# A change to a kernel

A Trainium2 kernel in Tile. Each change is traced through the code before it is run; then its result is given, and at the end why.

## The inputs

From the reference program:

~~~python
D_MODEL = 1024
BATCH = 1
SEQ = 1024
DEPTH = 1
CHUNK = 64
Q_BLOCK = 128
PLE_DIM = 256
GDN_HEADS = 4
GDN_DK = 128
GDN_DV = 128
GDN_CONV = 4
MLA_HEADS = 4
MLA_NOPE = 128
MLA_ROPE = 64
MLA_V = 128
MLA_Q_LORA = 384
MLA_KV_LORA = 256
ROPE_THETA = 10000.0
D_FF = 2816
FFN_CONV = 3
ALPHA = (2.0 * DEPTH) ** 0.25
BETA = (8.0 * DEPTH) ** -0.25
NORM_EPS = 1e-6
GDN_QK = GDN_HEADS * GDN_DK
GDN_VW = GDN_HEADS * GDN_DV
D_IN = 2 * GDN_QK + 2 * GDN_VW + 2 * GDN_HEADS + MLA_Q_LORA + MLA_KV_LORA + MLA_ROPE
D_MIX = GDN_VW + MLA_HEADS * MLA_V
kernel_name = "hybrid_gdn_mla_convffn_deepnorm"
_drawn_inputs = setup_inputs
def setup_inputs(seed: int = 0) -> dict:
    key = jax.random.key(seed)
    ks = jax.random.split(key, 24)
    f32 = jnp.float32
    L = DEPTH
    def nrm(k, shape, scale):
        return jax.random.normal(k, shape, f32) * scale
    dt = jnp.exp(jax.random.uniform(ks[5], (L, GDN_HEADS), f32, math.log(1e-3), math.log(1e-1)))
    return {
        "x": nrm(ks[0], (BATCH, SEQ, D_MODEL), 1.0),
        "p": nrm(ks[1], (L, BATCH, SEQ, PLE_DIM), 1.0),
        "w_in": nrm(ks[2], (L, D_MODEL, D_IN), D_MODEL ** -0.5),
        "gdn_conv_w": nrm(ks[3], (L, GDN_CONV, 2 * GDN_QK + GDN_VW), GDN_CONV ** -0.5),
        "gdn_a_log": jnp.log(jax.random.uniform(ks[4], (L, GDN_HEADS), f32, 1.0, 16.0)),
        "gdn_dt_bias": dt + jnp.log(-jnp.expm1(-dt)),
        "gdn_norm_g": 1.0 + nrm(ks[6], (L, GDN_DV), 0.02),
        "mla_q_norm_g": 1.0 + nrm(ks[7], (L, MLA_Q_LORA), 0.02),
        "mla_w_q_up": nrm(ks[8], (L, MLA_Q_LORA, MLA_HEADS * (MLA_NOPE + MLA_ROPE)), MLA_Q_LORA ** -0.5),
        "mla_kv_norm_g": 1.0 + nrm(ks[9], (L, MLA_KV_LORA), 0.02),
        "mla_w_kv_up": nrm(ks[10], (L, MLA_KV_LORA, MLA_HEADS * (MLA_NOPE + MLA_V)), MLA_KV_LORA ** -0.5),
        "w_out": nrm(ks[11], (L, D_MIX, D_MODEL), BETA * D_MIX ** -0.5),
        "ln1_g": 1.0 + nrm(ks[12], (L, D_MODEL), 0.02),
        "ln1_b": nrm(ks[13], (L, D_MODEL), 0.02),
        "ffn_w_up": nrm(ks[14], (L, D_MODEL, 2 * D_FF), D_MODEL ** -0.5),
        "ffn_conv_w": nrm(ks[15], (L, FFN_CONV, 2 * D_FF), FFN_CONV ** -0.5),
        "ffn_conv_b": nrm(ks[16], (L, 2 * D_FF), 0.01),
        "ffn_w_down": nrm(ks[17], (L, D_FF, D_MODEL), BETA * D_FF ** -0.5),
        "ple_w_gate": nrm(ks[18], (L, D_MODEL, D_MODEL), D_MODEL ** -0.5),
        "ple_b_gate": nrm(ks[19], (L, D_MODEL), 0.01),
        "ple_w_proj": nrm(ks[20], (L, PLE_DIM, D_MODEL), BETA * PLE_DIM ** -0.5),
        "ln2_g": 1.0 + nrm(ks[21], (L, D_MODEL), 0.02),
        "ln2_b": nrm(ks[22], (L, D_MODEL), 0.02),
    }
def setup_inputs(seed=0):
    import zlib
    import numpy as np
    out = dict(_drawn_inputs(seed))
    spreads = {}
    factors = {'gdn_a_log': 2.87,
     'gdn_norm_g': 39.16,
     'mla_q_norm_g': 8.0,
     'mla_kv_norm_g': 8.0,
     'ln1_g': 2.844,
     'ln1_b': 2.722,
     'ffn_conv_b': 8.0,
     'ple_b_gate': 200.0,
     'ln2_g': 20.707,
     'ln2_b': 21.331}
    for name, (base, spread) in spreads.items():
        noise = np.random.default_rng([zlib.crc32(name.encode()), seed]).standard_normal(out[name].shape)
        drawn = base * np.exp(spread * noise) if base else spread * noise
        out[name] = __import__('jax').numpy.asarray(drawn.astype(out[name].dtype))
    for name, factor in factors.items():
        out[name] = (out[name] * factor).astype(out[name].dtype)
    return out
~~~

## The kernel

This version passes the check below. Parts that the changes do not touch are left out, as marked.

~~~python
from contextlib import ExitStack
import numpy as np
import concourse.bass as bass
import concourse.tile as tile
from concourse import mybir
from concourse._compat import with_exitstack
F32 = mybir.dt.float32
F32R = mybir.dt.float32r
I32 = mybir.dt.int32
AF = mybir.ActivationFunctionType
ALU = mybir.AluOpType
AX = mybir.AxisListType
P = 128
SEQ = 1024
D = 1024
NH = 4
NTB = SEQ // P
NKT = D // P
D_FF = 2816
NFT = D_FF // P
O_Z = 1536
O_A = 2048
O_CQ = 2056
O_CKV = 2440
O_KR = 2696
ALPHA = 2.0 ** 0.25
EPS = 1e-6
BIG = 2.0 ** 100
SCALE = 192.0 ** -0.5
GROUP = 2
def _constants():
    i = np.arange(P)
    ident = np.eye(P, dtype=np.float32)
    utri = (i[:, None] <= i[None, :]).astype(np.float32)
    trist = (i[:, None] > i[None, :]).astype(np.float32)
    mask = np.where(i[None, :] <= i[:, None], 0.0, -BIG).astype(np.float32)
    ones = np.ones((P, P), np.float32)
    mats = np.concatenate([ident, utri, trist, ones, mask], axis=1)
    inv = (10000.0 ** (-np.arange(0, 64, 2, dtype=np.float64) / 64.0)).astype(np.float32)
    ang = np.arange(SEQ, dtype=np.float32)[None, :] * inv[:, None]
    cos = np.cos(ang.astype(np.float64)).astype(np.float32)
    sin = np.sin(ang.astype(np.float64)).astype(np.float32)
    rope = np.stack([np.tile(cos, (4, 1)), np.tile(sin, (4, 1))])
    return np.ascontiguousarray(mats), np.ascontiguousarray(rope)
@with_exitstack
def hybrid_block_kernel(
    ctx: ExitStack,
    tc: tile.TileContext,
    x, p, w_in, gdn_conv_w, gdn_a_log, gdn_dt_bias, gdn_norm_g, mla_q_norm_g, mla_w_q_up,
    mla_kv_norm_g, mla_w_kv_up, w_out, ln1_g, ln1_b, ffn_w_up, ffn_conv_w, ffn_conv_b,
    ffn_w_down, ple_w_gate, ple_b_gate, ple_w_proj, ln2_g, ln2_b, c_mats, c_rope, out,
):
    nc = tc.nc
    xf, pf, of = x[0], p[0, 0], out[0]
    cpool = ctx.enter_context(tc.tile_pool(name="cpool", bufs=1))
    sb = ctx.enter_context(tc.tile_pool(name="sb", bufs=1))
    tiny = ctx.enter_context(tc.tile_pool(name="tiny", bufs=2))
    psum = ctx.enter_context(tc.tile_pool(name="psum", bufs=2, space=bass.MemoryType.PSUM))
    BUFS = {"s": 46, "gt": 14, "gp": 10, "raw": 3, "whi": 3, "wlo": 3}
    def sbuf(tag, shape, name, dt=F32):
        return sb.tile(shape, dt, tag=tag, bufs=BUFS[tag], name=name)
    def S(name, shape=None, dt=F32):
        return sbuf("s", shape or [P, 512], name, dt)
    def SR(name, shape=None):
        return S(name, shape, F32R)
    def H(name, shape=None, dt=F32):
        return sbuf("gt", shape or [P, 512], name, dt)
    def HR(name, shape=None):
        return H(name, shape, F32R)
    def A(name):
        return psum.tile([P, 1024], F32, tag="A", name=name)
    def B(name, shape=None):
        return psum.tile(shape or [P, 512], F32, tag="B", name=name)
    def G(name, shape=None):
        return psum.tile(shape or [P, 512], F32, tag="G", name=name)
    def T(name, n, dt=F32):
        return tiny.tile([P, n], dt, tag=name, name=name)
    def f32(ap):
        return ap.bitcast(F32)
    def split_w(src, shape, name):
        raw = sbuf("raw", shape, f"{name}_raw")
        if not isinstance(src, (list, tuple)):
            src = [(raw, src)]
        else:
            src = [(f(raw), s) for f, s in src]
        for d, s in src:
            nc.sync.dma_start(out=d, in_=s)
        hi = sbuf("whi", shape, f"{name}_hi", F32R)
        lo = sbuf("wlo", shape, f"{name}_lo", F32R)
        nc.scalar.copy(hi, raw)
        nc.vector.tensor_sub(lo, raw, f32(hi))
        return hi, lo
    def split(hi, lo, src):
        nc.scalar.copy(hi, src)
        nc.vector.tensor_sub(lo, src, f32(hi))
    def mm3(outs, nk, w_hi, w_lo, r_hi, r_lo):
        for i, o in enumerate(outs):
            for w, r, n in ((w_hi, r_hi, 0), (w_lo, r_hi, 1), (w_hi, r_lo, 2)):
                for k in range(nk):
                    nc.tensor.matmul(o, w(k), r(k, i), start=n == 0 and k == 0, stop=n == 2 and k == nk - 1)
    def rsqrt(y, v, n):
        t = T(f"rs_t{n}", n, I32)
        a = T(f"rs_a{n}", n)
        nc.vector.tensor_single_scalar(t, v.bitcast(I32), 1, op=ALU.logical_shift_right)
        nc.vector.tensor_scalar(y.bitcast(I32), t, -1.0, float(0x5F3759DF), op0=ALU.mult, op1=ALU.add)
        for _ in range(3):
            nc.vector.tensor_mul(a, v, y)
            nc.vector.scalar_tensor_tensor(a, a, -0.5, y, op0=ALU.mult, op1=ALU.mult)
            nc.vector.scalar_tensor_tensor(y, a, 1.5, y, op0=ALU.add, op1=ALU.mult)
    mats = cpool.tile([P, 5, P], F32, name="mats")
    nc.sync.dma_start(out=mats, in_=c_mats.rearrange("p (m c) -> p m c", c=P))
    ident, utri, trist, ones = (mats[:, i] for i in range(4))
    matr = cpool.tile([P, 3, P], F32R, name="matr")
    nc.vector.tensor_copy(matr[:, 0], ident)
    nc.vector.tensor_copy(matr[:, 1], utri)
    nc.vector.tensor_copy(matr[:, 2], mats[:, 4])
    identr, utrir, maskr = (matr[:, i] for i in range(3))
    gab = cpool.tile([P, 8], F32, name="gab")
    nc.gpsimd.dma_start(out=gab[:, 0:4], in_=gdn_dt_bias.partition_broadcast(P).rearrange("p o h -> p (o h)"))
    nc.gpsimd.dma_start(out=gab[:, 4:8], in_=gdn_a_log.partition_broadcast(P).rearrange("p o h -> p (o h)"))
    junk = cpool.tile([P, P], F32, name="junk")
    eps_t = cpool.tile([P, 1], F32, name="eps_t")
    nc.vector.memset(eps_t, EPS)
    xh = [[None, None] for _ in range(NKT)]
    xl = [[None, None] for _ in range(NKT)]
    xr = []
    for t in range(NTB):
        y = sbuf("gp", [P, 1024], f"xr{t}")
        nc.sync.dma_start(out=y, in_=xf[t * P:(t + 1) * P])
        xr.append(y)
    for hf in range(2):
        for k in range(NKT):
            ps = (B, G)[k % 2](f"xT{hf}{k}")
            for t in range(4):
                nc.tensor.transpose(ps[:, t * P:(t + 1) * P], xr[hf * 4 + t][:, k * P:(k + 1) * P], ident)
            xh[k][hf], xl[k][hf] = SR(f"xh{k}{hf}"), SR(f"xl{k}{hf}")
            split(xh[k][hf], xl[k][hf], ps)
    w_in_v = w_in[0].rearrange("(k p) f -> p k f", p=P)
    def project(name, cols, m=P):
        src = []
        at = 0
        for c0, n in cols:
            src.append((lambda raw, at=at, n=n: raw[:, :, at:at + n], w_in_v[:, :, c0:c0 + n]))
            at += n
        hi, lo = split_w(src, [P, NKT, m], name)
        ps = A(name)
        mm3([ps[0:m, 0:512], ps[0:m, 512:1024]], NKT, lambda k: hi[:, k], lambda k: lo[:, k],
            lambda k, i: xh[k][i], lambda k, i: xl[k][i])
        return ps
    def conv_taps(dst, ps, taps, width):
        for i in range(1, width):
            for hf in range(2):
                lo_t = i if hf == 0 else 0
                d = dst[hf][:, lo_t:512]
                s = ps[:, hf * 512 + lo_t - i:hf * 512 + 512 - i]
                nc.vector.scalar_tensor_tensor(d, s, taps[i], d, op0=ALU.mult, op1=ALU.add)
# ... lines 157 to 163 left out
    vec1 = cpool.tile([P, 54], F32, name="vec1")
    nc.vector.tensor_copy(vec1, pv)
    ps = project("w_rab", [(O_KR, 64), (O_A, 8)], 72)
    krr = [S("krr0", [64, 512]), S("krr1", [64, 512])]
    abT = [S("abT0", [8, 512]), S("abT1", [8, 512])]
    for hf in range(2):
# ... lines 170 to 175 left out
    gs = cpool.tile([P, 8, NTB, NH], F32, name="gs")
    beta, nbe, egc, erev, etot, rq, g_t, tmp32 = (gs[:, i] for i in range(8))
# ... lines 178 to 201 left out
    g_hi = cpool.tile([P, NTB, NH], F32R, name="g_hi")
    g_lo = cpool.tile([P, NTB, NH], F32R, name="g_lo")
# ... lines 204 to 217 left out
    def qkv_tile(f, name):
        ps = project(name, [(f * P, P)])
        y = [S(f"{name}_0"), S(f"{name}_1")]
        taps = [vec1[:, (3 - i) * 12 + f:(3 - i) * 12 + f + 1] for i in range(4)]
        for hf in range(2):
            nc.scalar.activation(y[hf], ps[:, hf * 512:hf * 512 + 512], AF.Identity, scale=taps[0])
        conv_taps(y, ps, taps, 4)
        for hf in range(2):
            nc.scalar.activation(y[hf], y[hf], AF.Silu)
        return y
    def heads(ap):
        return ap.rearrange("p (h c) -> p h c", c=P)
    def bc(col):
        return col.unsqueeze(2).broadcast_to([P, NH, P])
    def sumsq(dst, ps):
        for h in range(NH):
            nc.scalar.activation(junk, ps[:, h * P:(h + 1) * P], AF.Square, accum_out=dst[:, h:h + 1])
# ... lines 235 to 259 left out
        hf, c = t // 4, slice((t % 4) * P, (t % 4 + 1) * P)
        ps = G(f"kt_ps{t}")
        for h in range(NH):
            nc.tensor.transpose(ps[:, hs[h]], kt[h][hf][:, c], ident)
        ss, rk = T("k_ss", NH), T("k_rk", NH)
# ... lines 265 to 268 left out
        nc.vector.tensor_tensor(heads(kn), heads(ps), bc(rk), op=ALU.mult)
# ... lines 270 to 310 left out
    def inverse(t, PS):
# ... lines 312 to 344 left out
        nc.vector.tensor_copy(u[0:64, :, 64:128], pu2)
        nc.gpsimd.memset(u[32:64, :, 0:32], 0.0)
        nc.gpsimd.memset(u[96:128, :, 64:96], 0.0)
        nc.gpsimd.memset(u[64:128, :, 0:64], 0.0)
        yield
    for t in range(0, NTB, 2):
        for _ in zip(inverse(t, B), inverse(t + 1, G)):
            pass
# ... lines 353 to 358 left out
        ps = project(f"z{h}", [(O_Z + h * P, P)])
        for hf in range(2):
# ... lines 361 to 365 left out
    def load_chunk(name, a, t):
        y = H(f"{name}{t}")
        nc.sync.dma_start(out=heads(y), in_=qv_v[a, :, :, t * P:(t + 1) * P])
        return y
    def before(t):
        kk = kl[t][:, 0]
# ... lines 372 to 375 left out
        for h in range(NH):
            nc.tensor.matmul(qk[:, hs[h]], kk[:, hs[h]], qc[:, hs[h]], start=True, stop=True)
        nc.vector.tensor_mul(et, qk, et)
        qp = B(f"qt_ps{t}")
        for h in range(NH):
            nc.tensor.transpose(qp[:, hs[h]], qc[:, hs[h]], ident)
        ss, rr = T("q_ss", NH), T("q_rr", NH)
        sumsq(ss, qp)
        nc.vector.tensor_scalar_add(ss, ss, EPS)
        rsqrt(rr, ss, NH)
        nc.vector.tensor_scalar_mul(rq[:, t], rr, P ** -0.5)
        vc = load_chunk("vc", 0, t)
        vp = B(f"v_ps{t}")
        for h in range(NH):
            nc.tensor.transpose(vp[:, hs[h]], vc[:, hs[h]], ident)
        r = H(f"r{t}")
        nc.vector.tensor_tensor(heads(r), heads(vp), bc(beta[:, t]), op=ALU.mult)
        kd = H(f"kdc{t}")
        nc.sync.dma_start(out=kd, in_=kd_d[t])
        return qc, et, r, kd
    def step(t, state, r, kd):
        kk, u = kl[t][:, 0], kl[t][:, 1]
        if state is not None:
# ... lines 399 to 401 left out
            for h in range(NH):
                nc.vector.scalar_tensor_tensor(r[:, hs[h]], ks[:, hs[h]], nbe[:, t, h:h + 1], r[:, hs[h]], op0=ALU.mult, op1=ALU.add)
        vnp = G(f"vn_ps{t}")
        for h in range(NH):
            nc.tensor.matmul(vnp[:, hs[h]], u[:, hs[h]], r[:, hs[h]], start=True, stop=True)
        vn = H(f"vn{t}")
        nc.scalar.copy(vn, vnp)
        if t == NTB - 1:
            return vn, None
        sps = G(f"s_ps{t}")
        for h in range(NH):
            nc.tensor.matmul(sps[:, hs[h]], kd[:, hs[h]], vn[:, hs[h]], start=True, stop=True)
        new = H(f"state{t}")
        if state is None:
            nc.vector.tensor_copy(new, sps)
        else:
            for h in range(NH):
                nc.vector.scalar_tensor_tensor(new[:, hs[h]], state[:, hs[h]], etot[:, t, h:h + 1], sps[:, hs[h]], op0=ALU.mult, op1=ALU.add)
        return vn, new
    def after(t, state, qc, et, vn):
        o = H(f"o{t}")
        if state is not None:
# ... lines 424 to 426 left out
            for h in range(NH):
                nc.scalar.mul(o[:, hs[h]], o1[:, hs[h]], egc[:, t, h:h + 1])
        o2 = G(f"o2_ps{t}")
        for h in range(NH):
            nc.tensor.matmul(o2[:, hs[h]], et[:, hs[h]], vn[:, hs[h]], start=True, stop=True)
        if state is not None:
            nc.vector.tensor_add(o, o2, o)
        else:
            nc.vector.tensor_copy(o, o2)
        ms, f1, f2 = T("o_ms", NH), T("o_f1", NH), T("o_f2", NH)
        sumsq(ms, o)
        nc.vector.tensor_mul(f1, ms, rq[:, t])
        nc.vector.scalar_tensor_tensor(f1, f1, 1.0 / P, rq[:, t], op0=ALU.mult, op1=ALU.mult)
        nc.vector.tensor_scalar_add(f1, f1, EPS)
        rsqrt(f2, f1, NH)
        nc.vector.tensor_mul(f2, f2, rq[:, t])
        nc.vector.tensor_tensor(heads(o), heads(o), bc(f2), op=ALU.mult)
        return o
    def mix_out(t, o):
        op = B(f"oT_ps{t}")
        for h in range(NH):
            nc.tensor.transpose(op[:, hs[h]], o[:, hs[h]], ident)
        zc = load_chunk("zc", 2, t)
        nc.vector.scalar_tensor_tensor(zc, op, vec1[:, 48:49], zc, op0=ALU.mult, op1=ALU.mult)
        nc.sync.dma_start(out=mix_d[t // 4, :, :, (t % 4) * P:(t % 4 + 1) * P], in_=heads(zc))
    ready, stepped, outs = {}, {}, {}
    states = [None]
    def scan(t):
        if t < NTB:
            qc, et, r, kd = ready.pop(t)
            vn, new = step(t, states[-1], r, kd)
            stepped[t] = (states[-1], qc, et, vn)
            states.append(new)
        if t - 1 in stepped:
            outs[t - 1] = after(t - 1, *stepped.pop(t - 1))
        if t + 2 < NTB:
            ready[t + 2] = before(t + 2)
        if t - 2 in outs:
            mix_out(t - 2, outs.pop(t - 2))
    ready[0], ready[1] = before(0), before(1)
    def compress(name, col, n):
        raws, tot = [], None
        for f in range(n):
            ps = project(f"{name}{f}", [(col + f * P, P)])
            raw, sq = [], []
            for hf in range(2):
                c = slice(hf * 512, hf * 512 + 512)
                y, q2 = S(f"{name}{f}_{hf}"), S(f"{name}q{f}_{hf}")
                nc.vector.tensor_copy(y, ps[:, c])
                nc.scalar.activation(q2, ps[:, c], AF.Square)
                if tot is not None:
                    nc.gpsimd.tensor_tensor(tot[hf], tot[hf], q2, op=ALU.add)
                raw.append(y)
                sq.append(q2)
            raws.append(raw)
            tot = tot or sq
            yield raws, tot
    def compress_norm(name, n, gcol, raws, tot):
        hi, lo = [[None, None] for _ in range(n)], [[None, None] for _ in range(n)]
        ssp = A(f"{name}_ss")
        for hf in range(2):
            ss = ssp[:, hf * 512:hf * 512 + 512]
            nc.tensor.matmul(ss, ones, tot[hf], start=True, stop=True)
            rs = tot[hf]
            nc.scalar.activation(rs, ss, AF.Sqrt, scale=1.0 / (n * P), bias=eps_t)
            nc.vector.reciprocal(rs, rs)
            for f in range(n):
                y = raws[f][hf]
                nc.vector.scalar_tensor_tensor(y, y, vec1[:, gcol + f:gcol + f + 1], rs, op0=ALU.mult, op1=ALU.mult)
                hi[f][hf], lo[f][hf] = SR(f"{name}h{f}_{hf}"), SR(f"{name}l{f}_{hf}")
                split(hi[f][hf], lo[f][hf], y)
        return hi, lo
    for got in compress("ckv", O_CKV, 2):
        pass
    scan(0)
    ckh, ckl = compress_norm("ckv", 2, 52, *got)
    for f, got in enumerate(compress("cq", O_CQ, 3)):
# ... lines 504 to 507 left out
    for hf in range(2):
        for lst, i in ((cos, 0), (sin, 1)):
            y = S(f"rope{i}{hf}")
            nc.sync.dma_start(out=y, in_=c_rope[i, :, hf * 512:hf * 512 + 512])
            lst.append(y)
    k_hh, k_ll = [], []
    for hf in range(2):
# ... lines 515 to 520 left out
        nc.vector.tensor_add(c1[32:64], c1[32:64], c2[32:64])
        hh, ll = SR(f"k_hh{hf}"), SR(f"k_ll{hf}", [64, 512])
        split(hh[0:64], ll, c1)
        nc.sync.dma_start(out=f32(hh[64:128]), in_=f32(hh[0:64]))
        k_hh.append(hh)
        k_ll.append(ll)
    wq_v = mla_w_q_up[0].rearrange("(k p) (h c) -> p k h c", p=P, c=192)
    rps = []
    for i in range(2):
        hi, lo = split_w([(lambda raw, k=k: raw[:, k].rearrange("p (h c) -> p h c", c=32), wq_v[:, k, :, 128 + 32 * i:160 + 32 * i]) for k in range(3)],
                         [P, 3, P], f"wqr{i}")
        ps = A(f"qr{i}")
        mm3([ps[:, 0:512], ps[:, 512:1024]], 3, lambda k: hi[:, k], lambda k: lo[:, k],
            lambda k, i_: cqh[k][i_], lambda k, i_: cql[k][i_])
        rps.append(ps)
    q_rot = [[None, None] for _ in range(NH)]
    for hf in range(2):
# ... lines 538 to 543 left out
        nc.vector.tensor_sub(m[0], m[0], m[1])
        nc.vector.tensor_add(m[2], m[2], m[3])
        for h in range(NH):
            q_rot[h][hf] = SR(f"q_rot{h}_{hf}")
        for i in range(2):
            hi, lo = SR(f"qrh{i}{hf}"), SR(f"qrl{i}{hf}")
            split(hi, lo, m[2 * i])
            for h in range(NH):
                nc.sync.dma_start(out=f32(q_rot[h][hf][32 * i:32 * i + 32]), in_=f32(hi[32 * h:32 * h + 32]))
                nc.sync.dma_start(out=f32(q_rot[h][hf][64 + 32 * i:96 + 32 * i]), in_=f32(lo[32 * h:32 * h + 32]))
    wkv_v = mla_w_kv_up[0].rearrange("(k p) (h c) -> p k h c", p=P, c=256)
    mm_d = tc.dram_tile([NH, P, 2, 512], F32, name="mm_d")
    values, keys, queries = {}, {}, {}
    def value_pair(h):
        wh, wl = split_w([(lambda raw, k=k: raw[:, k].rearrange("p (h c) -> p h c", c=P), wkv_v[:, k, h:h + 2, 128:256]) for k in range(2)],
                         [P, 2, 256], f"wv{h}")
        values[h // 2] = []
        for t2 in range(NTB // 2):
            if t2 % 2 == 0:
                pa = A(f"v_{h}_{t2}").rearrange("p (a b c) -> p a b c", b=2, c=256)
            ps = pa[:, t2 % 2]
            for tt in range(2):
                t = 2 * t2 + tt
                c = slice((t % 4) * P, (t % 4 + 1) * P)
                mm3([ps[:, tt]], 2, lambda k: ckh[k][t // 4][:, c], lambda k: ckl[k][t // 4][:, c],
                    lambda k, i: wh[:, k], lambda k, i: wl[:, k])
            v = sbuf("gp", [P, 2, 2, 256], f"v{h}_{t2}", F32R)
            split(v[:, 0], v[:, 1], ps)
            values[h // 2].append(v)
    def up(name, src, nk, chi, clo):
        hi, lo = split_w(src, [P, nk, P], f"w{name}")
        ps = A(name)
        mm3([ps[:, 0:512], ps[:, 512:1024]], nk, lambda k: hi[:, k], lambda k: lo[:, k],
            lambda k, i: chi[k][i], lambda k, i: clo[k][i])
        oh, ol = [], []
        for hf in range(2):
            a, b = SR(f"{name}h{hf}"), SR(f"{name}l{hf}")
            split(a, b, ps[:, hf * 512:hf * 512 + 512])
            oh.append(a)
            ol.append(b)
        return oh, ol
    def head_in(h):
        keys[h] = up(f"kn{h}", wkv_v[:, :, h, 0:128], 2, ckh, ckl)
        queries[h] = up(f"qn{h}", wq_v[:, :, h, 0:128], 3, cqh, cql)
    def scores(h, qq):
        (knh, knl), (qnh, qnl) = keys[h], queries[h]
        prob = []
        for qb in (2 * qq, 2 * qq + 1):
            nk = (qb + 1) * P
            qs = slice((qb % 4) * P, (qb % 4 + 1) * P)
            hf = qb // 4
            ps = A(f"s{h}_{qb}")
            for b in range((nk + 511) // 512):
                n = max(256, min(512, nk - 512 * b))
                o_ = ps[:, b * 512:b * 512 + n]
                nc.tensor.matmul(o_, qnh[hf][:, qs], knh[b][:, 0:n], start=True, stop=False)
# ... lines 600 to 602 left out
                nc.tensor.matmul(o_, q_rot[h][hf][0:64, qs], k_ll[b][:, 0:n], start=False, stop=True)
            nc.vector.memset(ps[0:64, nk - 64:nk], -3.0e38)
            mx = T("mx", 1)
            nc.vector.tensor_reduce(mx, ps[:, 0:nk], axis=AX.X, op=ALU.max)
            nc.vector.tensor_scalar_mul(mx, mx, -SCALE)
            sm, rinv = T("sm", 1), T("rinv", 1)
            y = sbuf("gp", [P, 1024], f"p{h}_{qb}")
            nc.scalar.activation(y[:, 0:nk], ps[:, 0:nk], AF.Exp, bias=mx, scale=SCALE, accum_out=sm)
            nc.vector.reciprocal(rinv, sm)
            nc.vector.tensor_scalar_mul(y[:, 0:nk], y[:, 0:nk], rinv)
            prob.append(y)
        return prob
    def attend(h, qq, prob):
        pts = []
        for j2 in range(qq + 1):
            pt = G(f"pt{h}_{qq}_{j2}", [P, 2, 256])
            for jj in range(2):
                j = 2 * j2 + jj
                for qi in range(2):
                    d = pt[:, jj, qi * P:(qi + 1) * P]
                    if j > 2 * qq + qi:
                        nc.vector.memset(d, 0.0)
                    else:
                        nc.tensor.transpose(d, prob[qi][:, j * P:(j + 1) * P], ident)
            a, b = HR(f"pth{h}_{qq}_{j2}", [P, 2, 256]), HR(f"ptl{h}_{qq}_{j2}", [P, 2, 256])
            split(a, b, pt)
            pts.append((a, b))
        v = values[h // 2]
        vs = slice((h % 2) * P, (h % 2 + 1) * P)
        ov = B(f"ov{h}_{qq}", [P, 256])
        mm3([ov], 2 * qq + 2, lambda j: v[j // 2][:, 0, j % 2, vs], lambda j: v[j // 2][:, 1, j % 2, vs],
            lambda j, i: pts[j // 2][0][:, j % 2], lambda j, i: pts[j // 2][1][:, j % 2])
        y = H(f"ovs{h}_{qq}", [P, 256])
        nc.scalar.copy(y, ov)
        nc.sync.dma_start(out=mm_d[h, :, qq // 2, (qq % 2) * 256:(qq % 2) * 256 + 256], in_=y)
    value_pair(0)
# ... lines 639 to 641 left out
    for h in range(NH):
        for qq in range(NTB // 2):
            prob = scores(h, qq)
            if h == 0:
# ... lines 646 to 648 left out
            todo = (h, qq, prob)
            if qq == 1 and h < NH - 1:
                if h % 2 == 1:
                    value_pair(h + 1)
                head_in(h + 1)
    attend(*todo)
    def broadcast_row(name, src):
        y = [S(f"{name}0"), S(f"{name}1")]
        for i in range(2):
            nc.sync.dma_start(out=y[i], in_=src[:, i * 512:i * 512 + 512].partition_broadcast(P).rearrange("p o c -> p (o c)"))
        return y
    def split_wide(name, src, k2):
        raw = sbuf("raw", [P, 2, 512], f"{name}_raw")
        nc.sync.dma_start(out=raw, in_=src)
        res = []
        for i in range(2):
            a, b = SR(f"{name}h{i}"), SR(f"{name}l{i}")
            split(a, b, raw[:, i])
            res.append((a, b))
        return res
    def layer_norm(r, g, b):
        st, mv, v, rs = T("ln_st", 12), T("ln_mv", 2), T("ln_v", 1), T("ln_rs", 1)
        for i in range(2):
            nc.vector.bn_stats(st[:, 6 * i:6 * i + 6], r[i])
        nc.vector.bn_aggr(mv, st)
        nc.vector.tensor_scalar_add(v, mv[:, 1:2], EPS)
        rsqrt(rs, v, 1)
        for i in range(2):
            nc.vector.tensor_scalar(r[i], r[i], mv[:, 0:1], rs, op0=ALU.subtract, op1=ALU.mult)
            nc.gpsimd.tensor_tensor(r[i], r[i], g[i], op=ALU.mult)
            nc.vector.tensor_add(r[i], r[i], b[i])
    w_out_v = w_out[0].rearrange("(k p) c -> p k c", p=P)
    wo = [[None, None] for _ in range(NKT)]
    for dh in range(2):
        for k2 in range(NKT // 2):
            res = split_wide(f"wo{dh}{k2}", w_out_v[:, 2 * k2:2 * k2 + 2, dh * 512:dh * 512 + 512], k2)
            for i in range(2):
                wo[2 * k2 + i][dh] = res[i]
    g1, b1 = broadcast_row("g1", ln1_g), broadcast_row("b1", ln1_b)
    hT_h = [[None, None] for _ in range(NKT)]
    hT_l = [[None, None] for _ in range(NKT)]
    acc = []
    for t in range(NTB):
        hf, c = t // 4, slice((t % 4) * P, (t % 4 + 1) * P)
        mh, ml = split_w([(lambda raw: raw[:, 0:NH], mix_d[hf, :, :, c]),
                          (lambda raw: raw[:, NH:], mm_d[:, :, hf, c].rearrange("h p c -> p h c"))],
                         [P, NKT, P], f"mix{t}")
        xr = sbuf("raw", [P, 1024], f"xres{t}")
        nc.sync.dma_start(out=xr, in_=xf[t * P:(t + 1) * P])
        rt = sbuf("gp", [P, 2, 512], f"h{t}")
        r = [rt[:, 0], rt[:, 1]]
        for dh in range(2):
            ps = B(f"mixp{t}{dh}")
            mm3([ps], NKT, lambda k: mh[:, k], lambda k: ml[:, k],
                lambda k, i: wo[k][dh][0], lambda k, i: wo[k][dh][1])
            nc.vector.scalar_tensor_tensor(r[dh], xr[:, dh * 512:dh * 512 + 512], ALPHA, ps, op0=ALU.mult, op1=ALU.add)
        layer_norm(r, g1, b1)
        acc.append(r)
    for hf in range(2):
        for k in range(NKT):
            ps = G(f"hT{hf}{k}")
            for t in range(4):
                nc.tensor.transpose(ps[:, t * P:(t + 1) * P], acc[hf * 4 + t][k // 4][:, (k % 4) * P:(k % 4 + 1) * P], ident)
            hT_h[k][hf], hT_l[k][hf] = SR(f"hTh{k}{hf}"), SR(f"hTl{k}{hf}")
            split(hT_h[k][hf], hT_l[k][hf], ps)
    pT = [[None, None] for _ in range(2)]
    for hf in range(2):
        pr = sbuf("raw", [P, 4, 256], f"pr{hf}")
        nc.sync.dma_start(out=pr, in_=pf[hf * 512:hf * 512 + 512].rearrange("(t p) c -> p t c", p=P))
        for k in range(2):
            ps = B(f"pT{hf}{k}")
            for t in range(4):
                nc.tensor.transpose(ps[:, t * P:(t + 1) * P], pr[:, t, k * P:(k + 1) * P], ident)
            a, b = HR(f"pTh{hf}{k}"), HR(f"pTl{hf}{k}")
            split(a, b, ps)
            pT[k][hf] = (a, b)
    w_gate_v = ple_w_gate[0].rearrange("(k p) c -> p k c", p=P)
    w_proj_v = ple_w_proj[0].rearrange("(k p) c -> p k c", p=P)
    bg = broadcast_row("bg", ple_b_gate)
    for cq4 in range(4):
        c0 = cq4 * 256
        dh, cs = c0 // 512, slice(c0 % 512, c0 % 512 + 256)
        wpr, wph, wpl = S(f"wpr{cq4}", [P, 2, 256]), SR(f"wph{cq4}", [P, 2, 256]), SR(f"wpl{cq4}", [P, 2, 256])
        nc.sync.dma_start(out=wpr, in_=w_proj_v[:, :, c0:c0 + 256])
        split(wph, wpl, wpr)
        wg = [split_w(w_gate_v[:, 4 * i:4 * i + 4, c0:c0 + 256], [P, 4, 256], f"wg{cq4}{i}") for i in range(2)]
        for t in range(NTB):
            c, hf = slice((t % 4) * P, (t % 4 + 1) * P), t // 4
            gp = B(f"gp{cq4}{t}", [P, 256])
            mm3([gp], NKT, lambda k: hT_h[k][hf][:, c], lambda k: hT_l[k][hf][:, c],
                lambda k, i: wg[k // 4][0][:, k % 4], lambda k, i: wg[k // 4][1][:, k % 4])
            pp = G(f"pp{cq4}{t}", [P, 256])
            mm3([pp], 2, lambda k: pT[k][hf][0][:, c], lambda k: pT[k][hf][1][:, c],
                lambda k, i: wph[:, k], lambda k, i: wpl[:, k])
            y = S(f"gt{cq4}{t}", [P, 256])
            nc.vector.tensor_add(y, gp, bg[dh][:, cs])
            nc.scalar.activation(y, y, AF.Sigmoid)
            nc.vector.tensor_mul(y, pp, y)
            nc.vector.scalar_tensor_tensor(acc[t][dh][:, cs], acc[t][dh][:, cs], ALPHA, y, op0=ALU.mult, op1=ALU.add)
    vec2 = cpool.tile([P, 2 * 88], F32, name="vec2")
    cw_v = ffn_conv_w[0].rearrange("t (f p) -> t f p", p=P)
    cb_v = ffn_conv_b[0].rearrange("(f p) -> f p", p=P)
    for i, srcs in enumerate(((cw_v[0], cw_v[1]), (cw_v[2], cb_v))):
        rows2 = S(f"rows2{i}", [88, P])
        for j, s in enumerate(srcs):
            nc.sync.dma_start(out=rows2[44 * j:44 * j + 44], in_=s)
        pv = B(f"pv2{i}", [P, 88])
        nc.tensor.transpose(pv, rows2, ident[0:88, 0:88])
        nc.vector.tensor_copy(vec2[:, 88 * i:88 * i + 88], pv)
    w_up_v = ffn_w_up[0].rearrange("(k p) f -> p k f", p=P)
    def up_tile(f, name):
        hi, lo = split_w(w_up_v[:, :, f * P:(f + 1) * P], [P, NKT, P], name)
        ps = A(name)
        mm3([ps[:, 0:512], ps[:, 512:1024]], NKT, lambda k: hi[:, k], lambda k: lo[:, k],
            lambda k, i: hT_h[k][i], lambda k, i: hT_l[k][i])
        y = [S(f"{name}_0"), S(f"{name}_1")]
        taps = [vec2[:, (2 - i) * 44 + f:(2 - i) * 44 + f + 1] for i in range(3)]
        for hf in range(2):
            nc.scalar.activation(y[hf], ps[:, hf * 512:hf * 512 + 512], AF.Identity, scale=taps[0], bias=vec2[:, 132 + f:133 + f])
        conv_taps(y, ps, taps, 3)
        return y
    def down(group, gT, wd, last):
        for t in range(NTB):
            c, hf = slice((t % 4) * P, (t % 4 + 1) * P), t // 4
            for dh in range(2):
                ps = (B, G)[dh](f"dn{group}_{t}{dh}")
                mm3([ps], len(gT), lambda k: gT[k][hf][0][:, c], lambda k: gT[k][hf][1][:, c],
                    lambda k, i: wd[k][dh][0], lambda k, i: wd[k][dh][1])
                nc.vector.tensor_add(acc[t][dh], ps, acc[t][dh])
            if last:
                layer_norm(acc[t], g2, b2)
                for dh in range(2):
                    nc.sync.dma_start(out=of[t * P:(t + 1) * P, dh * 512:dh * 512 + 512], in_=acc[t][dh])
    g2 = b2 = None
    gT, wd = [], []
    for f in range(NFT):
        gate = up_tile(f, f"fg{f}")
        up_ = up_tile(NFT + f, f"fu{f}")
        parts = []
        for hf in range(2):
            nc.scalar.activation(gate[hf], gate[hf], AF.Silu)
            nc.vector.tensor_mul(up_[hf], up_[hf], gate[hf])
            a, b = HR(f"gTh{f}_{hf}"), HR(f"gTl{f}_{hf}")
            split(a, b, up_[hf])
            parts.append((a, b))
        gT.append(parts)
        wd.append(split_wide(f"wd{f}", ffn_w_down[0][f * P:(f + 1) * P, :].rearrange("p (h c) -> p h c", c=512), 0))
        last = f == NFT - 1
        if last:
                    g2, b2 = broadcast_row("g2", ln2_g), broadcast_row("b2", ln2_b)
        if len(gT) == GROUP or last:
            down(f, gT, wd, last)
            gT, wd = [], []
_INS = ["x", "p", "w_in", "gdn_conv_w", "gdn_a_log", "gdn_dt_bias", "gdn_norm_g", "mla_q_norm_g", "mla_w_q_up",
        "mla_kv_norm_g", "mla_w_kv_up", "w_out", "ln1_g", "ln1_b", "ffn_w_up", "ffn_conv_w", "ffn_conv_b",
        "ffn_w_down", "ple_w_gate", "ple_b_gate", "ple_w_proj", "ln2_g", "ln2_b"]
_OUTS = [((1, 1024, 1024), "float32")]
def kernel(**inputs):
# ... lines 807 to 812 left out
    for name, a in given + [("c_mats", mats), ("c_rope", rope)]:
        arrays[f"in_{name}_dram"] = a
        args.append(nc.dram_tensor(f"in_{name}_dram", a.shape, mybir.dt.from_np(a.dtype), kind="ExternalInput").ap())
    for i, (shape, dtype) in enumerate(_OUTS):
        dt = mybir.dt.from_np(np.dtype(dtype))
        args.append(nc.dram_tensor(f"out_{i}_dram", shape, dt, kind="ExternalOutput").ap())
    with tile.TileContext(nc) as tc:
        hybrid_block_kernel(tc, *args)
    r = _run(nc, [arrays], core_ids=[0])
    got = tuple(r.results[0][f"out_{i}_dram"] for i in range(len(_OUTS)))
    return got[0]
~~~

## The check

Each version is built for the chip and then run in the instruction-level simulator with its race detector on. The run must end, and the outputs must be finite and agree with the reference within bounds. A version can fail by a data race, a semaphore race, a deadlock, NaN or inf, wrong values, a read of memory that it has not written, or a refusal by the build. The simulator fills memory that was never written with NaN and refuses most reads of bytes that still belong to an earlier tile. Tile gives a tile its slot at its first write; tiles of one tag take their slots in the order in which the code first writes them, while other ready work may be reordered; a deadlock over slots is found when the kernel is built. The race detector takes semaphore waits and drains, with what follows from them, as order. Queue order serves between TensorE's matmuls and transposes, except in the row-tile case below; on another engine it does not order a compute instruction's write after an earlier compute instruction's read, whatever the distance. It also counts as data races, when nothing orders them, two engines on one PSUM bank and 32-partition quadrant, reads included; two matmuls from different row tiles of one tiling mode into one bank and quadrant; and two Pool instructions in which different Q7 cores both read or both write the same 16 partitions, the cores being counted from each operand's start partition. A wait on an engine's compute instruction covers its earlier compute instructions. Most reads of SBUF or PSUM bytes last written under another tensor's name are refused, padding included.

## Change 1, to the kernel above

~~~diff
--- before.py
+++ after.py
@@ -28,6 +28,7 @@
 BIG = 2.0 ** 100
 SCALE = 192.0 ** -0.5
 GROUP = 2
+LAST = 4
 def _constants():
     i = np.arange(P)
     ident = np.eye(P, dtype=np.float32)
@@ -56,7 +57,7 @@
     sb = ctx.enter_context(tc.tile_pool(name="sb", bufs=1))
     tiny = ctx.enter_context(tc.tile_pool(name="tiny", bufs=2))
     psum = ctx.enter_context(tc.tile_pool(name="psum", bufs=2, space=bass.MemoryType.PSUM))
-    BUFS = {"s": 46, "gt": 14, "gp": 10, "raw": 3, "whi": 3, "wlo": 3}
+    BUFS = {"s": 45, "gt": 16, "gp": 10, "raw": 3, "whi": 3, "wlo": 3}
     def sbuf(tag, shape, name, dt=F32):
         return sb.tile(shape, dt, tag=tag, bufs=BUFS[tag], name=name)
     def S(name, shape=None, dt=F32):
@@ -77,7 +78,7 @@
         return tiny.tile([P, n], dt, tag=name, name=name)
     def f32(ap):
         return ap.bitcast(F32)
-    def split_w(src, shape, name):
+    def split_w(src, shape, name, sub=None):
         raw = sbuf("raw", shape, f"{name}_raw")
         if not isinstance(src, (list, tuple)):
             src = [(raw, src)]
@@ -87,12 +88,11 @@
             nc.sync.dma_start(out=d, in_=s)
         hi = sbuf("whi", shape, f"{name}_hi", F32R)
         lo = sbuf("wlo", shape, f"{name}_lo", F32R)
-        nc.scalar.copy(hi, raw)
-        nc.vector.tensor_sub(lo, raw, f32(hi))
+        split(hi, lo, raw, sub)
         return hi, lo
-    def split(hi, lo, src):
+    def split(hi, lo, src, sub=None):
         nc.scalar.copy(hi, src)
-        nc.vector.tensor_sub(lo, src, f32(hi))
+        (sub or nc.vector).tensor_tensor(lo, src, f32(hi), op=ALU.subtract)
     def mm3(outs, nk, w_hi, w_lo, r_hi, r_lo):
         for i, o in enumerate(outs):
             for w, r, n in ((w_hi, r_hi, 0), (w_lo, r_hi, 1), (w_hi, r_lo, 2)):
@@ -379,11 +379,9 @@
         qp = B(f"qt_ps{t}")
         for h in range(NH):
             nc.tensor.transpose(qp[:, hs[h]], qc[:, hs[h]], ident)
-        ss, rr = T("q_ss", NH), T("q_rr", NH)
+        ss = T("q_ss", NH)
         sumsq(ss, qp)
-        nc.vector.tensor_scalar_add(ss, ss, EPS)
-        rsqrt(rr, ss, NH)
-        nc.vector.tensor_scalar_mul(rq[:, t], rr, P ** -0.5)
+        nc.vector.tensor_scalar(rq[:, t], ss, EPS, P * EPS, op0=ALU.add, op1=ALU.mult)
         vc = load_chunk("vc", 0, t)
         vp = B(f"v_ps{t}")
         for h in range(NH):
@@ -435,12 +433,9 @@
             nc.vector.tensor_copy(o, o2)
         ms, f1, f2 = T("o_ms", NH), T("o_f1", NH), T("o_f2", NH)
         sumsq(ms, o)
-        nc.vector.tensor_mul(f1, ms, rq[:, t])
-        nc.vector.scalar_tensor_tensor(f1, f1, 1.0 / P, rq[:, t], op0=ALU.mult, op1=ALU.mult)
-        nc.vector.tensor_scalar_add(f1, f1, EPS)
+        nc.vector.scalar_tensor_tensor(f1, ms, 1.0 / P, rq[:, t], op0=ALU.mult, op1=ALU.add)
         rsqrt(f2, f1, NH)
-        nc.vector.tensor_mul(f2, f2, rq[:, t])
-        nc.vector.tensor_tensor(heads(o), heads(o), bc(f2), op=ALU.mult)
+        nc.gpsimd.tensor_tensor(heads(o), heads(o), bc(f2), op=ALU.mult)
         return o
     def mix_out(t, o):
         op = B(f"oT_ps{t}")
@@ -468,16 +463,18 @@
         raws, tot = [], None
         for f in range(n):
             ps = project(f"{name}{f}", [(col + f * P, P)])
-            raw, sq = [], []
+            if f < 2:
+                whole = sbuf("gp", [P, 2, 512], f"{name}{f}")
+                raw = [whole[:, 0], whole[:, 1]]
+            else:
+                raw = [S(f"{name}{f}_0"), S(f"{name}{f}_1")]
+            sq = [S(f"{name}q{f}_0"), S(f"{name}q{f}_1")]
             for hf in range(2):
                 c = slice(hf * 512, hf * 512 + 512)
-                y, q2 = S(f"{name}{f}_{hf}"), S(f"{name}q{f}_{hf}")
-                nc.vector.tensor_copy(y, ps[:, c])
-                nc.scalar.activation(q2, ps[:, c], AF.Square)
+                nc.scalar.copy(raw[hf], ps[:, c])
+                nc.scalar.activation(sq[hf], ps[:, c], AF.Square)
                 if tot is not None:
-                    nc.gpsimd.tensor_tensor(tot[hf], tot[hf], q2, op=ALU.add)
-                raw.append(y)
-                sq.append(q2)
+                    nc.gpsimd.tensor_tensor(tot[hf], tot[hf], sq[hf], op=ALU.add)
             raws.append(raw)
             tot = tot or sq
             yield raws, tot
@@ -494,7 +491,7 @@
                 y = raws[f][hf]
                 nc.vector.scalar_tensor_tensor(y, y, vec1[:, gcol + f:gcol + f + 1], rs, op0=ALU.mult, op1=ALU.mult)
                 hi[f][hf], lo[f][hf] = SR(f"{name}h{f}_{hf}"), SR(f"{name}l{f}_{hf}")
-                split(hi[f][hf], lo[f][hf], y)
+                split(hi[f][hf], lo[f][hf], y, nc.gpsimd)
         return hi, lo
     for got in compress("ckv", O_CKV, 2):
         pass
@@ -528,7 +525,7 @@
     rps = []
     for i in range(2):
         hi, lo = split_w([(lambda raw, k=k: raw[:, k].rearrange("p (h c) -> p h c", c=32), wq_v[:, k, :, 128 + 32 * i:160 + 32 * i]) for k in range(3)],
-                         [P, 3, P], f"wqr{i}")
+                         [P, 3, P], f"wqr{i}", nc.gpsimd)
         ps = A(f"qr{i}")
         mm3([ps[:, 0:512], ps[:, 512:1024]], 3, lambda k: hi[:, k], lambda k: lo[:, k],
             lambda k, i_: cqh[k][i_], lambda k, i_: cql[k][i_])
@@ -547,7 +544,7 @@
             q_rot[h][hf] = SR(f"q_rot{h}_{hf}")
         for i in range(2):
             hi, lo = SR(f"qrh{i}{hf}"), SR(f"qrl{i}{hf}")
-            split(hi, lo, m[2 * i])
+            split(hi, lo, m[2 * i], nc.gpsimd)
             for h in range(NH):
                 nc.sync.dma_start(out=f32(q_rot[h][hf][32 * i:32 * i + 32]), in_=f32(hi[32 * h:32 * h + 32]))
                 nc.sync.dma_start(out=f32(q_rot[h][hf][64 + 32 * i:96 + 32 * i]), in_=f32(lo[32 * h:32 * h + 32]))
@@ -556,7 +553,7 @@
     values, keys, queries = {}, {}, {}
     def value_pair(h):
         wh, wl = split_w([(lambda raw, k=k: raw[:, k].rearrange("p (h c) -> p h c", c=P), wkv_v[:, k, h:h + 2, 128:256]) for k in range(2)],
-                         [P, 2, 256], f"wv{h}")
+                         [P, 2, 256], f"wv{h}", nc.gpsimd)
         values[h // 2] = []
         for t2 in range(NTB // 2):
             if t2 % 2 == 0:
@@ -571,7 +568,7 @@
             split(v[:, 0], v[:, 1], ps)
             values[h // 2].append(v)
     def up(name, src, nk, chi, clo):
-        hi, lo = split_w(src, [P, nk, P], f"w{name}")
+        hi, lo = split_w(src, [P, nk, P], f"w{name}", nc.gpsimd)
         ps = A(name)
         mm3([ps[:, 0:512], ps[:, 512:1024]], nk, lambda k: hi[:, k], lambda k: lo[:, k],
             lambda k, i: chi[k][i], lambda k, i: clo[k][i])
@@ -652,39 +649,40 @@
                     value_pair(h + 1)
                 head_in(h + 1)
     attend(*todo)
-    def broadcast_row(name, src):
-        y = [S(f"{name}0"), S(f"{name}1")]
-        for i in range(2):
-            nc.sync.dma_start(out=y[i], in_=src[:, i * 512:i * 512 + 512].partition_broadcast(P).rearrange("p o c -> p (o c)"))
+    def broadcast_row(name, src, tag):
+        y = sbuf(tag, [P, 2, 512], name)
+        nc.sync.dma_start(out=y, in_=src.rearrange("o (h c) -> o h c", c=512).partition_broadcast(P).rearrange("p o h c -> p (o h) c"))
         return y
-    def split_wide(name, src, k2):
+    def split_wide(name, src, tag):
         raw = sbuf("raw", [P, 2, 512], f"{name}_raw")
         nc.sync.dma_start(out=raw, in_=src)
-        res = []
+        if tag == "s":
+            parts = [(SR(f"{name}h{i}"), SR(f"{name}l{i}")) for i in range(2)]
+        else:
+            hi, lo = sbuf(tag, [P, 2, 512], f"{name}h", F32R), sbuf(tag, [P, 2, 512], f"{name}l", F32R)
+            parts = [(hi[:, i], lo[:, i]) for i in range(2)]
         for i in range(2):
-            a, b = SR(f"{name}h{i}"), SR(f"{name}l{i}")
-            split(a, b, raw[:, i])
-            res.append((a, b))
-        return res
-    def layer_norm(r, g, b):
-        st, mv, v, rs = T("ln_st", 12), T("ln_mv", 2), T("ln_v", 1), T("ln_rs", 1)
+            split(*parts[i], raw[:, i])
+        return parts
+    def layer_norm(r, g, b, mul):
+        st, mv, v, rs, nm = T("ln_st", 12), T("ln_mv", 2), T("ln_v", 1), T("ln_rs", 1), T("ln_nm", 1)
         for i in range(2):
-            nc.vector.bn_stats(st[:, 6 * i:6 * i + 6], r[i])
+            nc.vector.bn_stats(st[:, 6 * i:6 * i + 6], r[:, i])
         nc.vector.bn_aggr(mv, st)
         nc.vector.tensor_scalar_add(v, mv[:, 1:2], EPS)
         rsqrt(rs, v, 1)
-        for i in range(2):
-            nc.vector.tensor_scalar(r[i], r[i], mv[:, 0:1], rs, op0=ALU.subtract, op1=ALU.mult)
-            nc.gpsimd.tensor_tensor(r[i], r[i], g[i], op=ALU.mult)
-            nc.vector.tensor_add(r[i], r[i], b[i])
+        nc.vector.scalar_tensor_tensor(nm, mv[:, 0:1], -1.0, rs, op0=ALU.mult, op1=ALU.mult)
+        nc.scalar.activation(r, r, AF.Identity, scale=rs, bias=nm)
+        mul.tensor_tensor(r, r, g, op=ALU.mult)
+        nc.vector.tensor_add(r, r, b)
     w_out_v = w_out[0].rearrange("(k p) c -> p k c", p=P)
     wo = [[None, None] for _ in range(NKT)]
     for dh in range(2):
         for k2 in range(NKT // 2):
-            res = split_wide(f"wo{dh}{k2}", w_out_v[:, 2 * k2:2 * k2 + 2, dh * 512:dh * 512 + 512], k2)
+            res = split_wide(f"wo{dh}{k2}", w_out_v[:, 2 * k2:2 * k2 + 2, dh * 512:dh * 512 + 512], "s")
             for i in range(2):
                 wo[2 * k2 + i][dh] = res[i]
-    g1, b1 = broadcast_row("g1", ln1_g), broadcast_row("b1", ln1_b)
+    g1, b1 = broadcast_row("g1", ln1_g, "gp"), broadcast_row("b1", ln1_b, "gp")
     hT_h = [[None, None] for _ in range(NKT)]
     hT_l = [[None, None] for _ in range(NKT)]
     acc = []
@@ -702,13 +700,13 @@
             mm3([ps], NKT, lambda k: mh[:, k], lambda k: ml[:, k],
                 lambda k, i: wo[k][dh][0], lambda k, i: wo[k][dh][1])
             nc.vector.scalar_tensor_tensor(r[dh], xr[:, dh * 512:dh * 512 + 512], ALPHA, ps, op0=ALU.mult, op1=ALU.add)
-        layer_norm(r, g1, b1)
-        acc.append(r)
+        layer_norm(rt, g1, b1, nc.gpsimd)
+        acc.append(rt)
     for hf in range(2):
         for k in range(NKT):
             ps = G(f"hT{hf}{k}")
             for t in range(4):
-                nc.tensor.transpose(ps[:, t * P:(t + 1) * P], acc[hf * 4 + t][k // 4][:, (k % 4) * P:(k % 4 + 1) * P], ident)
+                nc.tensor.transpose(ps[:, t * P:(t + 1) * P], acc[hf * 4 + t][:, k // 4, (k % 4) * P:(k % 4 + 1) * P], ident)
             hT_h[k][hf], hT_l[k][hf] = SR(f"hTh{k}{hf}"), SR(f"hTl{k}{hf}")
             split(hT_h[k][hf], hT_l[k][hf], ps)
     pT = [[None, None] for _ in range(2)]
@@ -724,7 +722,7 @@
             pT[k][hf] = (a, b)
     w_gate_v = ple_w_gate[0].rearrange("(k p) c -> p k c", p=P)
     w_proj_v = ple_w_proj[0].rearrange("(k p) c -> p k c", p=P)
-    bg = broadcast_row("bg", ple_b_gate)
+    bg = broadcast_row("bg", ple_b_gate, "gp")
     for cq4 in range(4):
         c0 = cq4 * 256
         dh, cs = c0 // 512, slice(c0 % 512, c0 % 512 + 256)
@@ -741,10 +739,10 @@
             mm3([pp], 2, lambda k: pT[k][hf][0][:, c], lambda k: pT[k][hf][1][:, c],
                 lambda k, i: wph[:, k], lambda k, i: wpl[:, k])
             y = S(f"gt{cq4}{t}", [P, 256])
-            nc.vector.tensor_add(y, gp, bg[dh][:, cs])
+            nc.vector.tensor_add(y, gp, bg[:, dh, cs])
             nc.scalar.activation(y, y, AF.Sigmoid)
             nc.vector.tensor_mul(y, pp, y)
-            nc.vector.scalar_tensor_tensor(acc[t][dh][:, cs], acc[t][dh][:, cs], ALPHA, y, op0=ALU.mult, op1=ALU.add)
+            nc.vector.scalar_tensor_tensor(acc[t][:, dh, cs], acc[t][:, dh, cs], ALPHA, y, op0=ALU.mult, op1=ALU.add)
     vec2 = cpool.tile([P, 2 * 88], F32, name="vec2")
     cw_v = ffn_conv_w[0].rearrange("t (f p) -> t f p", p=P)
     cb_v = ffn_conv_b[0].rearrange("(f p) -> f p", p=P)
@@ -774,11 +772,10 @@
                 ps = (B, G)[dh](f"dn{group}_{t}{dh}")
                 mm3([ps], len(gT), lambda k: gT[k][hf][0][:, c], lambda k: gT[k][hf][1][:, c],
                     lambda k, i: wd[k][dh][0], lambda k, i: wd[k][dh][1])
-                nc.vector.tensor_add(acc[t][dh], ps, acc[t][dh])
+                nc.vector.tensor_add(acc[t][:, dh], ps, acc[t][:, dh])
             if last:
-                layer_norm(acc[t], g2, b2)
-                for dh in range(2):
-                    nc.sync.dma_start(out=of[t * P:(t + 1) * P, dh * 512:dh * 512 + 512], in_=acc[t][dh])
+                layer_norm(acc[t], g2, b2, nc.gpsimd if t < NTB - 2 else nc.vector)
+                nc.sync.dma_start(out=of[t * P:(t + 1) * P], in_=acc[t].rearrange("p h c -> p (h c)"))
     g2 = b2 = None
     gT, wd = [], []
     for f in range(NFT):
@@ -792,11 +789,12 @@
             split(a, b, up_[hf])
             parts.append((a, b))
         gT.append(parts)
-        wd.append(split_wide(f"wd{f}", ffn_w_down[0][f * P:(f + 1) * P, :].rearrange("p (h c) -> p h c", c=512), 0))
+        src = ffn_w_down[0][f * P:(f + 1) * P, :].rearrange("p (h c) -> p h c", c=512)
+        wd.append(split_wide(f"wd{f}", src, "gp" if f == NFT - LAST else "s"))
         last = f == NFT - 1
         if last:
-                    g2, b2 = broadcast_row("g2", ln2_g), broadcast_row("b2", ln2_b)
-        if len(gT) == GROUP or last:
+            g2, b2 = broadcast_row("g2", ln2_g, "raw"), broadcast_row("b2", ln2_b, "raw")
+        if last or f < NFT - LAST and len(gT) == GROUP:
             down(f, gT, wd, last)
             gT, wd = [], []
 _INS = ["x", "p", "w_in", "gdn_conv_w", "gdn_a_log", "gdn_dt_bias", "gdn_norm_g", "mla_q_norm_g", "mla_w_q_up",
~~~

### Trace

1. Hunks in order.
   - `LAST = 4`; `BUFS` has `s` 46→45 and `gt` 14→16.
   - `split`/`split_w` gain `sub`; the subtraction becomes `tensor_tensor(..., op=ALU.subtract)`.
   - `before`: `rq[:, t]` gets `(ss + EPS) * P*EPS`; `q_rr` goes. `after`: `f1` is one instruction, and the last multiply moves to `nc.gpsimd`.
   - `compress`: raws for f<2 go to tag `gp`, and the PSUM copies move to ScalarE.
   - `nc.gpsimd` is passed in `compress_norm`, `wqr`, `qrh`, `wv` and `up`.
   - `broadcast_row` gives one [P,2,512] tile (`gp`, `raw`); `split_wide` takes a tag; `layer_norm` runs over the whole tile with `ln_nm`; `acc` holds tiles.
   - The tail forms one group of four `f`, with `wd18` in `gp`.

2. Is the new `rq` algebra equal to the old? The old q factor is a = (ss+EPS)^-0.5 · P^-0.5, and the output factor is a/sqrt(a²·ms/P + EPS). That is 1/sqrt(ms/P + EPS/a²), with EPS/a² = EPS·P·(ss+EPS). The new `tensor_scalar(rq, ss, EPS, P * EPS, add, mult)` gives exactly that term, and `f1 = ms*(1/P) + rq`. `rsqrt(f2, f1, NH)` then yields the factor with no trailing multiply. The visible uses of `rq` are only these; parts of `before` and `after` are left out and are not guessed. The value stays positive, so the bit-trick seed holds.

3. Is every GpSimd operand in SBUF? The Trainium skill says GpSimd has no PSUM port. `split_w` passes `raw`, `hi`, `lo`, all in pool `sb`. `compress_norm` passes `y` from `raws` (`gp` or `s`). The `o` multiply reads `H` and `tiny` tiles. In `qrh`, `m` is made in left-out lines, but `nc.vector.tensor_sub(m[0], m[0], m[1])` has two tensor inputs, and VectorE may take at most one from PSUM, so with correct values at least one is SBUF; the later in-place target `m[2]` is of the same kind. Splits from PSUM (`xT`, `hT`, `pT`, `pt`, `v`, `up` outputs) keep `sub=None`, hence VectorE. All these new Pool operands start at partition 0, so core numbers agree among them. The `u[32:64]`, `u[96:128]` and `u[64:128]` memsets start elsewhere.

4. Does `gp` with 10 slots hold? `xr0..7` use 8. If `kl` is in `gp` as well (its allocation is left out), it needs 8, leaving 2. `ckv0`, `ckv1` fill those; `compress_norm("ckv")` finishes with them earlier in the code than `cq0`, `cq1` are first written, and `cq2` goes to `s`. Worst count: 8+2 = 10. Later `g1`, `b1` and `h0..h7` make 10; `bg` is the eleventh and takes the slot of `g1` or `b1`, whose last reader is `layer_norm` for t=7, written before it. At f=18 the live set is 8 `acc`, and `bg` and the other row are finished, so `wd18h` and `wd18l` get two slots. It fits.

5. Does `s` with 45 hold? Count the attention peak, where `head_in(1)` is called after `scores(0, 1)`. `ckh/ckl` are 8, `cqh/cql` 12, `k_hh/k_ll` 4. `q_rot` is 8, but `q_rot[0][0]` is last read with qb=3, so 7. Head 0 keeps 4 key tiles and 2 query tiles of hf=1. The sum is 37; `keys[1]` and `queries[1]` add 8, giving exactly 45. Would 45 wait on later work? The releases used come from `scores(0, 1)`, already written; no cycle appears.

6. The `cq` phase: `xh/xl` 32, `ckh/ckl` 8, and at most 2 `krr`, so 42. `sq` for f=0 makes 44; `cqq1_0` makes 45, is added into `tot[0]` by Pool and freed before `cqq1_1` needs it. For f=2 the raws in `s` come after `project("cq2")`, the last reader of `xh`, so 32 slots open. Earlier phases with left-out allocations cannot be totalled.

7. Tail trips. f=0..17: groups of two through `f < NFT - LAST and len(gT) == GROUP`, nine calls of `down`. f=18..21: no call until `last`, so `len(gT)` is 4. `gt`: 4 tiles per f, 16 in all, which equals the new count; earlier tiles are released by the `down` at f=17. `s`: hT 32; at f=20 wd19 4 + gate/up 4 = 40, then wd20 makes 44; at f=21, 32+8+4 = 44, then wd21 follows with hT and gate/up finishing. Under 45. `raw`: `g2`, `b2` take 2 of 3, after `wd21` has been split, and nothing asks for `raw` again.

8. Space, since growth is 2 KiB net. `s` 45·2048 = 92160, `gt` 16·2048 = 32768, `gp` 40960, `raw`+`whi`+`wlo` 36864: 202752. Visible `cpool` tiles: 2560+1536+32+512+32+224+1024+256+704 = 6880. `tiny`, at 32-byte padding, about 18 tags × 2, near 1216. That is 210848 against about 212,800 (about 208 KiB), about 2.0 KB free. Left-out lines may add small tiles, for example an `rsqrt` on 32 columns costing 512. No visible line exceeds the limit, though the margin is the thinnest number here.

9. `layer_norm`: `nm = -mean*rs`, then ScalarE Identity gives r·rs − mean·rs, the same value as (r−mean)·rs to fp32 rounding. `scale=rs, bias=nm` are [P,1] SBUF pointers, which ACTIVATE takes. `nm` is written before it, and Tile adds the waits across VectorE, ScalarE and Pool. `mul` is Pool for t<6 and VectorE for t=6,7; the operands `r`, `g`, `b` are all [P,2,512].

10. Shapes. `src` is (1,1024): "o (h c) -> o h c" gives (1,2,512), broadcast (128,1,2,512), then (128,2,512). `acc[t][:, k // 4, ...]` with k=7 reads half 1, columns 384:512. The output DMA reads "p h c -> p (h c)", 1024 columns matching `of` rows. `wd[k][dh]` is a pair (hi, lo) in both branches of `split_wide`.

11. PSUM access in `compress`: both readers are now ScalarE, so the VectorE read of that bank disappears and no new engine pair arises.

12. Weighing. No race, uninitialised read or wrong formula was met. The riskiest new accesses are the exact fits: 45 in `s`, closed by qb=3 being the last read of `q_rot[0][0]`, and 16 in `gt`, closed by the `down` at f=17; next is the space total with its unseen small tiles. The forecast is that the version passes, with a build refusal or slot deadlock as the residual risks.

Verdict before the run: it passes the check (chance of passing: 84 in 100).

### Result

The version passed the check.

## Why change 1 passed

A near version deadlocked:

~~~text
DeadlockException: Deadlock detected!
Tile cqq0_1_2841 (needed by I-2843, InstActivation from kernel.py::471) is waiting for a slot of tag 's' of pool 'sb' (bufs=45); all of that tag's slots are held by ckvh0_0_2759, ckvh0_1_2772, ckvh1_0_2764, ckvh1_1_2777, ckvl0_0_2760, ckvl0_1_2773, ckvl1_0_2765, ckvl1_1_2778, cq0_0_2836, cq0_1_2840, cqq0_0_2837, krr0_304, krr1_305, xh00_100, xh01_172, xh10_109, xh11_181, xh20_118, xh21_190, xh30_127, xh31_199, xh40_136, xh41_208, xh50_145, xh51_217, xh60_154, xh61_226, xh70_163, xh71_235, xl00_101, xl01_173, xl10_110, xl11_182, xl20_119, xl21_191, xl30_128, xl31_200, xl40_137, xl41_209, xl50_1 [cut]
[cut]
~~~

From that version to this one:

~~~diff
--- before.py
+++ after.py
@@ -464,14 +464,16 @@
         for f in range(n):
             ps = project(f"{name}{f}", [(col + f * P, P)])
-            raw, sq = [], []
+            if f < 2:
+                whole = sbuf("gp", [P, 2, 512], f"{name}{f}")
+                raw = [whole[:, 0], whole[:, 1]]
+            else:
+                raw = [S(f"{name}{f}_0"), S(f"{name}{f}_1")]
+            sq = [S(f"{name}q{f}_0"), S(f"{name}q{f}_1")]
             for hf in range(2):
                 c = slice(hf * 512, hf * 512 + 512)
-                y, q2 = S(f"{name}{f}_{hf}"), S(f"{name}q{f}_{hf}")
-                nc.scalar.copy(y, ps[:, c])
-                nc.scalar.activation(q2, ps[:, c], AF.Square)
+                nc.scalar.copy(raw[hf], ps[:, c])
+                nc.scalar.activation(sq[hf], ps[:, c], AF.Square)
                 if tot is not None:
-                    nc.gpsimd.tensor_tensor(tot[hf], tot[hf], q2, op=ALU.add)
-                raw.append(y)
-                sq.append(q2)
+                    nc.gpsimd.tensor_tensor(tot[hf], tot[hf], sq[hf], op=ALU.add)
             raws.append(raw)
             tot = tot or sq
~~~

The near version stuck in the first query trip of `compress`, `cq` with f=0, after `BUFS` cut `s` to 45. The message gives the holders: 8 `ckv` hi/lo tiles, `krr0` and `krr1`, and xh/xl tiles (32 in code, list cut), 42 in all. The near version then puts `cq0_0`, `cqq0_0` and `cq0_1` in `s`, which makes 45, and `cqq0_1`, written by the Square activation, is the 46th.

The way out was shut, by inference from the code. The last printed readers of `xh`/`xl` are the matmuls of `project("cq2")`. They need a PSUM tile of tag "A", which has two: one is still being read for `cqq0_1`, the other goes to `cq1`. So the 32 tiles cannot go.

`whole = sbuf("gp", [P, 2, 512], f"{name}{f}")` takes the two raws out of `s`. The count becomes 42+2=44, both squares are written, the first "A" tile drains, and `cq2` can project and free the inputs. For f=2, `raw = [S(...)...]` comes after that.

The deciding rule, a slot at first write with one order per tag, is the checker's; the count comes from message and code.

On a chip. No chip run of this version is shown, and a pass in the simulator leaves that open.

The trace in hindsight. Step 6 decided it: 42, then 44 with both squares, the same place the message names. Step 12 instead ranks the later 45-slot attention fit as the riskiest. Step 9 is false in "`mul` is Pool for t<6 and VectorE for t=6,7": that holds only in `down`; the first `layer_norm` call passes `nc.gpsimd` for all eight t. Step 4 rests on a guess that `kl` sits in `gp` and leaves that tag's `v` and `p` tiles of the attention phase uncounted, and step 3 rests on `m` from left-out lines; the pass settles that `gp` with 10 slots is enough and that the build accepts those operands. The 210848-byte sum recounts correctly, and the pass settles the unseen remainder. Slots at 45 and 16 sufficed.

To carry over. When a tag loses a slot, count its live tiles at each first write while long-lived inputs still wait for their last reader, and check whether that reader needs a PSUM slot which the waiting write itself keeps busy.
